# A change to a kernel

A Trainium2 kernel in raw Bass. Each change is traced through the code before it is run; then its result is given, and at the end why.

## The inputs

From the reference program:

~~~python
D_MODEL = 2048
BATCH = 1
SEQ = 256
DEPTH = 2
N_MEM = 256
EPS = 1e-6
N_EVEN = (DEPTH + 1) // 2
N_ODD = DEPTH // 2
SB_HEADS = 4
SB_HEAD_DIM = 256
SB_WIDTH = SB_HEADS * SB_HEAD_DIM
SB_BLOCK = 128
SB_MASK_VALUE = -1e4
POOL_WINDOWS = (2, 4, 8, 16)
POOL_GROUPS = len(POOL_WINDOWS)
POOL_WIDTH = D_MODEL - SB_WIDTH
POOL_GROUP_DIM = POOL_WIDTH // POOL_GROUPS
EVEN_IN = 3 * SB_WIDTH + POOL_WIDTH
GLA_HEADS = 4
GLA_KEY_DIM = D_MODEL // 2
GLA_VAL_DIM = D_MODEL
GLA_HK = GLA_KEY_DIM // GLA_HEADS
GLA_HV = GLA_VAL_DIM // GLA_HEADS
GLA_GATE_RANK = 16
GLA_GATE_NORMALIZER = 16.0
GLA_CHUNK = 64
ODD_IN = 2 * GLA_KEY_DIM + 2 * GLA_VAL_DIM + GLA_GATE_RANK
X_HEADS = 4
X_HEAD_DIM = D_MODEL // X_HEADS
D_FF = -(-8 * D_MODEL // (3 * 256)) * 256
kernel_name = "stickbreak_pool_gla_hybrid_trunk"
F32 = jnp.float32
_drawn_inputs = setup_inputs
def setup_inputs(seed: int = 0) -> dict:
    key = jax.random.key(seed)
    ks = jax.random.split(key, 20)
    def nrm(k, shape, fan_in):
        return jax.random.normal(k, shape, F32) * (fan_in ** -0.5)
    D = D_MODEL
    return {
        "x": jax.random.normal(ks[0], (BATCH, SEQ, D), F32),
        "mem": jax.random.normal(ks[1], (BATCH, N_MEM, D), F32),
        "norms": 1.0 + 0.1 * jax.random.normal(ks[2], (DEPTH, 6, D), F32),
        "mem_norm": 1.0 + 0.1 * jax.random.normal(ks[3], (D,), F32),
        "even_w_in": nrm(ks[4], (N_EVEN, D, EVEN_IN), D),
        "pool_w": nrm(ks[5], (N_EVEN, POOL_GROUPS, POOL_GROUP_DIM, POOL_GROUP_DIM), POOL_GROUP_DIM),
        "pool_scale": 1.0 + 0.1 * jax.random.normal(ks[6], (N_EVEN, POOL_WIDTH), F32),
        "even_w_out": nrm(ks[7], (N_EVEN, D, D), D),
        "odd_w_in": nrm(ks[8], (N_ODD, D, ODD_IN), D),
        "gla_gate_w": nrm(ks[9], (N_ODD, GLA_GATE_RANK, GLA_KEY_DIM), GLA_GATE_RANK),
        "gla_gate_b": 0.1 * jax.random.normal(ks[10], (N_ODD, GLA_KEY_DIM), F32),
        "gla_gnorm": 1.0 + 0.1 * jax.random.normal(ks[11], (N_ODD, GLA_HV), F32),
        "odd_w_out": nrm(ks[12], (N_ODD, GLA_VAL_DIM, D), GLA_VAL_DIM),
        "xattn_wq": nrm(ks[13], (DEPTH, D, D), D),
        "xattn_wk": nrm(ks[14], (DEPTH, D, D), D),
        "xattn_wv": nrm(ks[15], (DEPTH, D, D), D),
        "xattn_wo": nrm(ks[16], (DEPTH, D, D), D),
        "ffn_w_gate": nrm(ks[17], (DEPTH, D, D_FF), D),
        "ffn_w_up": nrm(ks[18], (DEPTH, D, D_FF), D),
        "ffn_w_down": nrm(ks[19], (DEPTH, D_FF, D), D_FF),
    }
def setup_inputs(seed=0):
    import zlib
    import numpy as np
    out = dict(_drawn_inputs(seed))
    spreads = {}
    factors = {}
    for name, (base, spread) in spreads.items():
        noise = np.random.default_rng([zlib.crc32(name.encode()), seed]).standard_normal(out[name].shape)
        drawn = base * np.exp(spread * noise) if base else spread * noise
        out[name] = __import__('jax').numpy.asarray(drawn.astype(out[name].dtype))
    for name, factor in factors.items():
        out[name] = (out[name] * factor).astype(out[name].dtype)
    return out
~~~

## The kernel

This version passes the check below. Parts that the changes do not touch are left out, as marked.

~~~python
from collections import namedtuple
from contextlib import ExitStack
import concourse.bass as bass
from concourse import mybir
F32 = mybir.dt.float32
F32R = mybir.dt.float32r
ALU = mybir.AluOpType
ACT = mybir.ActivationFunctionType
AX_X = mybir.AxisListType.X
P = 128
NB = 512
EPS = 1e-6
MASKED = -1e4
CHUNK = 2048
W_SLOTS = 4
HALF = CHUNK // 2
WIDE = 5
WORK = 4
SUMMED = 11
B11, B12, B22, B21 = 0, 1, 2, 3
Strip = namedtuple("Strip", "c n g a u")
def build(nc, x, mem, norms, mem_norm, even_w_in, pool_w, pool_scale, even_w_out, odd_w_in, gate_w,
          gate_b, gnorm, odd_w_out, wq, wk, wv, wo, w_gate, w_up, w_down, out):
    T, D = x.shape
    MT = T // P
# ... lines 26 to 34 left out
    XH, XD = 4, D // 4
    assert (T, D, MT, KT, LAYERS) == (256, 2048, 2, 16, 2) and FF % NB == 0
    plan = {}
    at = {"c": 0, "n": 0, "g": 0, "a": 0, "u": 0, "r": 0, "rf": 0}
# ... lines 39 to 63 stand in the diff
        at["r"] += rounds if taken else 1
        at["rf"] += rounds
    stage("vec", rounds=1)
    stage("mem_norm", rounds=2)
# ... lines 68 to 70 left out
    for l in range(LAYERS):
# ... lines 72 to 96 left out
        stage(f"x_out{l}", (False, True))
        stage(f"pre_ff{l}", rounds=2)
        stage(f"gu{l}", (False,) + (True,) * (STRIPS - 1), rounds=STRIPS, taken=False)
        stage(f"down{l}", (True, True), sets=SETS)
# ... lines 101 to 113 stand in the diff
        return 32 * (SPILLS.index(name) + 1)
    def back_count(name):
        return 16 * (RELOADS.index(name) + 1)
    def turn_counts(name, i):
        pl, k = (plan["gla_qk_end"], 0) if name == "gla_qk" and i else (plan[name], i)
# ... lines 119 to 121 left out
    def strip_of(name, i=0):
        return plan[name]["strips"][i]
    def sums_used(name, i):
        return strip_of(name, i).c + 6 + W_SLOTS
    def cut(w, s):
        return w.rearrange("(s k p) n -> s p k n", s=4, p=P)[s]
    with ExitStack() as ctx:
        cursor = [(nc.sbuf_base + 31) // 32 * 32]
        def place(name, shape, dt, offset):
            return nc.alloc_sbuf_tensor_at(name, [P] + shape, dt, offset=offset)
# ... lines 132 to 138 left out
        def sem(name):
            return ctx.enter_context(nc.semaphore(name))
        KB = 1024
        wide = [sb(f"wide{k}", [CHUNK]) for k in range(WIDE)]
        w_hi = sb("w_hi", [W_SLOTS, CHUNK], F32R)
# ... lines 144 to 149 left out
        stage_at = cursor[0]
        nat = sb("nat", [2, MT, NB])
        area = cursor[0]
        cursor[0] += 56 * KB
        pre_gain = place("pre_gain", [D], F32, stage_at)
        gain = place("gain", [D], F32, area + 48 * KB)
# ... lines 156 to 183 left out
        pw = place("pw", [4, 2, 256], F32, area + 8 * KB)
        gv = place("gv", [MT, D], F32, area + 16 * KB)
        gr = place("gr", [MT, D], F32, area + 32 * KB)
        qi = place("qi", [8, NCH, CH], F32, area + 32 * KB)
        ki = place("ki", [8, NCH, CH], F32, area + 40 * KB)
        gb = place("gb", [8, NCH, CH], F32, area + 48 * KB)
# ... lines 190 to 204 stand in the diff
        tri = sb("tri", [P])
        ones = sb("ones", [P])
        vec_rows = sb("vec_rows", [P])
        vec = sb("vec", [32])
# ... lines 209 to 228 left out
        ps = ctx.enter_context(nc.psum_tensor("ps", [P, 8, NB], F32))
# ... lines 230 to 232 left out
        add_done = sem("add_done")
        snap = sem("snap")
        snaps_added = sem("snaps_added")
        prod_done = sem("prod_done")
        mid_taken = sem("mid_taken")
        sums_done = sem("sums_done")
        sums_hi = sem("sums_hi")
        sums_ready = sem("sums_ready")
        x_kept = sem("x_kept")
        x_back = sem("x_back")
        hi_done = sem("hi_done")
        lo_done = sem("lo_done")
        w_used = sem("w_used")
        m0_done = sem("m0_done")
        bank_free = [sem(f"bank_free{i}") for i in range(8)]
# ... lines 248 to 265 left out
        part_done = sem("part_done")
# ... lines 267 to 271 left out
        h_done = sem("h_done")
        x_done = sem("x_done")
        hi_ev = sem("hi_ev")
# ... lines 275 to 280 stand in the diff
        z_masked = sem("z_masked")
        l_done = sem("l_done")
        sp_done = sem("sp_done")
# ... lines 284 to 309 left out
        def stepper(eng, s):
            n = [0]
            def then(ins):
                n[0] += 1
                ins.then_inc(s, 1)
                eng.wait_ge(s, n[0])
# ... lines 316 to 322 left out
        def last_quad(st, chunks=None):
# ... lines 324 to 334 left out
        def _(sp):
            def load(n, src):
# ... lines 337 to 344 left out
                if n >= WIDE:
                    summed, count = slot_free[n - WIDE]
# ... lines 347 to 351 left out
            def strip(st, w0, col0, w1, col1):
                order = [(q, s) for q in range(2) for s in range(4)]
                if st.g is not None:
                    order = [(0, 0), (1, 0), (1, 1), (0, 1), (0, 2), (0, 3), (1, 2), (1, 3)]
# ... lines 356 to 370 left out
            for l in range(LAYERS):
                if l == 0:
                    strips("sb_qk", even_w_in)
                    strips("sb_vu", even_w_in, 2 * SBW)
                    strips("mix_out0", even_w_out)
                else:
                    strips("gla_qk", odd_w_in)
                    strips("gla_v", odd_w_in, 2 * GH * GK)
                    strips("gla_r", odd_w_in, 2 * GH * GK + GH * GV)
                    strips("mix_out1", odd_w_out)
                strips(f"xq{l}", wq[l])
                strips(f"x_out{l}", wo[l])
# ... lines 383 to 389 stand in the diff
                        load(st.n + k, w_down[l].rearrange("(s k p) n -> s p k n", k=4, p=P)[s][:, :, col:col + NB])
            for i, (m, cols) in enumerate(out_parts):
                sp.wait_ge(x_final, i + 1)
# ... lines 393 to 395 left out
        def _(pool):
            then = stepper(pool, pool_step)
            def load_gain(row):
                pool.dma_start(gain[:], row.partition_broadcast(P)).then_inc(gain_in, 16)
# ... lines 400 to 425 left out
            def reload_x(kept, used):
                pool.wait_ge(x_kept, kept_count(kept))
                pool.wait_ge(w_used, used)
                pool.dma_start(xres[:].rearrange("p m n -> p (m n)"), x_dram).then_inc(x_back, 16)
# ... lines 430 to 461 left out
            for l in range(LAYERS):
# ... lines 463 to 489 left out
                pool.wait_ge(h_done, 2 * NORMS.index(f"pre_x{l}") + 2)
                pool.dma_start(kx[:].rearrange("p k t -> p (k t)"), kv_dram[l, 0]).then_inc(kv_in, 16)
                spill_x(2 * (3 * l + 1))
                pool.wait_ge(w_used, sums_used(f"xq{l}", 1))
                pool.dma_start(vx[:].rearrange("p m n -> p (m n)"), kv_dram[l, 1]).then_inc(kv_in, 16)
                pool.wait_ge(pv_done, 8 * (l + 1))
                load_pre_gain(norms[l, 4])
                load_gain(norms[l, 3])
# ... lines 498 to 507 stand in the diff
                    roots([0, 1], rst)
                    nc.gpsimd.memset(gate_raw[0:96, :], 0.0).then_inc(gate_zero, 1)
                    pool.wait_ge(gate_zero, 1)
# ... lines 511 to 517 left out
        def _(act):
            then = stepper(act, act_step)
            act.dma_start(vec_rows[0:8, :], pool_scale.rearrange("(k p) -> k p", p=P)).then_inc(small_in, 16)
            act.dma_start(vec_rows[8:16, :], gate_b.rearrange("(k p) -> k p", p=P)).then_inc(small_in, 16)
            def landed(n):
                act.wait_ge(wide_full[n % WIDE], 16 * (n // WIDE + 1))
                return wide[n % WIDE][:]
            def hi(c, src):
                act.wait_ge(w_used, c + 1)
                nc.scalar.activation(w_hi[:, c % W_SLOTS, :], src, ACT.Copy).then_inc(hi_done, 2)
# ... lines 528 to 536 left out
            nothing = lambda: None
            def lead(st, before_1=nothing, before_3=nothing, before_2=nothing):
                if st.g is None:
                    split(st, 0)
                    before_1()
                    split(st, 1)
                    split(st, 2)
                    before_3()
                    split(st, 3)
                    return
                hi(st.c, landed(st.n + B11))
                before_1()
                act.wait_ge(add_done, 4 * st.g + 1)
                hi(st.c + 1, w_sum[:, (st.c + 1) % W_SLOTS, :])
                before_2()
                act.wait_ge(add_done, 4 * st.g + 3)
                hi(st.c + 2, wide[(st.n + B11) % WIDE][:])
                before_3()
                hi(st.c + 3, landed(st.n + B21))
# ... lines 556 to 562 left out
            def by_token(scale, m):
                return 1.0 if scale is None else scale[:, m:m + 1]
            def rest11(st, q_sb, p5_sb, reuse=(), before_5=nothing, before_9=nothing, scale=None, at_end=nothing,
# ... lines 566 to 570 left out
                before_8()
                snap_5(st)
                split_wide(8)
                before_9()
# ... lines 575 to 601 stand in the diff
                for m in range(MT):
                    if m == 0:
                        act.wait_ge(m0_done, st.a + 1)
                        for f in free:
                            act.wait_ge(*f)
                    else:
                        act.wait_ge(w_used, st.c + 9 + W_SLOTS)
                    nc.scalar.activation(dsts[m], ps[:, m, :], func, scale=by_token(scale, m)).then_inc(bank_free[m], 1)
            def token_hi(name):
                s_sum, s_hi, _ = sums_of(name)
                act.wait_ge(sums_done, SUM_STAGES.index(name) + 1)
                if name in KEPT:
                    act.wait_ge(x_kept, kept_count(name))
                nc.scalar.activation(s_hi[:], s_sum[:], ACT.Copy).then_inc(sums_hi, 1)
# ... lines 616 to 618 left out
            def round_transposes(name, m, chunks=(0,) * 4):
                pl = plan[name]
                for b in range(4):
                    if chunks[b]:
                        act.wait_ge(w_used, chunks[b] + W_SLOTS)
# ... lines 624 to 646 left out
            def transposed(name, dst, nxt, before_5=nothing, second=nothing, scale=None, pre=None, at_lead=nothing,
# ... lines 648 to 652 left out
                for i, st in enumerate(pl["strips"]):
# ... lines 654 to 661 left out
                    def reuse(q, i=i):
# ... lines 663 to 802 left out
            for l in range(LAYERS):
# ... lines 804 to 954 left out
                gu = pl["strips"]
                def silu(i):
                    for m in range(MT):
# ... lines 958 to 963 left out
                        if i < 2:
                            act.wait_ge(bank_free[2 + m], gu[i].u + 1)
                        else:
                            act.wait_ge(prod_done, l * 2 * (STRIPS - 1) + 2 * (i - 2) + m + 1)
                        nc.scalar.activation(nat[:, 1, m, :], ps[:, m, :], ACT.Silu, scale=by_token(rst, m))\
                            .then_inc(bank_free[m], 1)
                def take_mid(i):
                    for b in range(WORK, 8):
                        act.wait_ge(work_full[b], pl["rf"] + i + 1)
                    nc.scalar.activation(mid[:, 4 * i:4 * i + 4, :], ps[:, WORK:8, 0:T], ACT.Copy)\
                        .then_inc(mid_taken, 1)
                rest8(gu[0], late, lambda: (act.wait_ge(rstd_done, roots_until(f"pre_ff{l}")), silu(0)))
                lead(gu[1], before_2=lambda: token_hi(f"gu{l}"))
                for i in range(1, STRIPS):
# ... lines 978 to 980 left out
                    if i < STRIPS - 1:
                        lead(gu[i + 1], lambda: silu(i))
                d0, d1 = plan[f"down{l}"]["strips"]
                def first_tiles():
                    act.wait_ge(w_used, sums_used(f"gu{l}", STRIPS - 1))
# ... lines 986 to 999 stand in the diff
                        .then_inc(mid_hi, 1)
                def take_raw(q):
                    for m in range(MT):
                        if m == 0:
                            act.wait_ge(m0_done, d0.a + q + 1)
# ... lines 1005 to 1028 stand in the diff
                lead(d0, lambda: silu(STRIPS - 1), before_2=lambda: token_hi(f"down{l}"))
                rest_down(0)
# ... lines 1031 to 1036 stand in the diff
                    for m in range(MT):
                        square_parts(m, last[m], hx)
        @block.vector
        def _(dve):
            then = stepper(dve, dve_step)
            def src_of(n):
                return wide[n % WIDE][:]
            def split(st, s, halves=None):
# ... lines 1045 to 1049 left out
                for h in halves:
                    part = slice(h * HALF, (h + 1) * HALF)
                    dve.wait_ge(hi_done, 2 * c + h + 1)
# ... lines 1053 to 1055 left out
            def lo(c, src):
                dve.wait_ge(hi_done, 2 * (c + 1))
                nc.vector.tensor_tensor(w_lo[:, c % W_SLOTS, :], src, w_hi[:, c % W_SLOTS, :].bitcast(F32),
                                        ALU.subtract).then_inc(lo_done, 2)
            def add(out, a, b):
                nc.vector.tensor_tensor(out, a, b, ALU.add).then_inc(add_done, 1)
            def loaded(n):
                dve.wait_ge(wide_full[n % WIDE], 16 * (n // WIDE + 1))
            nothing = lambda: None
            def lead(st, before_1=nothing, before_3=nothing, before_2=nothing, second=nothing):
                if st.g is None:
                    split(st, 0)
                    before_1()
                    split(st, 1)
                    split(st, 2)
                    before_3()
                    split(st, 3)
                    return
                c, g = st.c, st.g
                b11, b12, b22, b21 = (src_of(st.n + k) for k in range(4))
                lo(c, b11)
                before_1()
                loaded(st.n + B11)
                loaded(st.n + B12)
                dve.wait_ge(w_used, c + 2)
                add(w_sum[:, (c + 1) % W_SLOTS, :], b11, b12)
                loaded(st.n + B22)
                dve.wait_ge(add_done, 4 * g + 1)
                add(b12, b22, b12)
                dve.wait_ge(add_done, 4 * g + 2)
                add(b11, b12, b11)
                before_2()
                lo(c + 1, w_sum[:, (c + 1) % W_SLOTS, :])
                second()
                lo(c + 2, b11)
                before_3()
                lo(c + 3, b21)
# ... lines 1093 to 1100 left out
            def rest11(st, before_5=nothing, before_7=nothing, before_9=nothing):
                c, g = st.c, st.g
                b11, b12, b22, b21 = (src_of(st.n + k) for k in range(4))
# ... lines 1104 to 1150 left out
            def token_lo(name):
                s_sum, s_hi, s_lo = sums_of(name)
                dve.wait_ge(sums_hi, SUM_STAGES.index(name) + 1)
                nc.vector.tensor_tensor(s_lo[:], s_sum[:], s_hi[:].bitcast(F32), ALU.subtract)\
                    .then_inc(sums_ready, 1)
# ... lines 1156 to 1455 left out
            for l in range(LAYERS):
# ... lines 1457 to 1653 left out
                gu = pl["strips"]
                def times_up(m):
                    dve.wait_ge(bank_free[m], gu[0].u + 2)
                    if m == 0:
                        dve.wait_ge(m0_done, gu[0].a + 2)
                    else:
                        dve.wait_ge(w_used, gu[0].c + 8 + W_SLOTS)
# ... lines 1661 to 1663 left out
                def gather(i, taken=False):
# ... lines 1665 to 1667 left out
                    for m, up in enumerate((q_sb, p5_sb)):
                        dve.wait_ge(bank_free[m], gu[i].u + 2)
                        dve.wait_ge(bank_free[2 + m], gu[i].u + 2)
                        nc.vector.scalar_tensor_tensor(out=nat[:, 0, m, :], in0=up[:], scalar=rst[:, m:m + 1],
                                                       in1=nat[:, 1, m, :], op0=ALU.mult, op1=ALU.mult)\
                            .then_inc(prod_done, 1)
                first_sums, other_sums = token_adds(f"gu{l}")
                rest8(gu[0], nothing, other_sums, lambda: (first_sums(), late()))
                lead(gu[1], before_3=lambda: times_up(1), before_2=lambda: (token_lo(f"gu{l}"), times_up(0)))
                for i in range(1, STRIPS):
                    rest11(gu[i])
                    if i < STRIPS - 1:
# ... lines 1680 to 1694 stand in the diff
                    dve.wait_ge(mid_hi, set_count(l, i, s))
                    nc.vector.tensor_tensor(act_lo[:, slot:slot + 4, :], mid[:, 8 + 4 * s:12 + 4 * s, :],
                                            act_hi[:, slot:slot + 4, :].bitcast(F32), ALU.subtract).then_inc(mid_lo, 1)
# ... lines 1698 to 1728 stand in the diff
                last_gu = STRIPS - 1
                lead(d0, before_3=lambda: gather(last_gu, True), before_2=lambda: token_lo(name),
                     second=lambda: right_banks(gu[last_gu], (q_sb[:], p5_sb[:])))
                rest_down(0)
                lead(d1)
# ... lines 1734 to 1740 left out
                for m in range(MT):
                    for b, n, _ in last[m]:
# ... lines 1743 to 1746 left out
                        else:
                            nc.vector.tensor_scalar(var[:, m:m + 1], ssq_part[:, m, 3:4], 1.0 / D, part[:, m:m + 1],
                                                    ALU.mult, ALU.add).then_inc(var_done, 1)
# ... lines 1750 to 1761 left out
        def _(pe):
# ... lines 1763 to 1765 left out
            def mm(dst, lhs, rhs, start=True, stop=True, loose=False):
                return nc.tensor.matmul(dst, lhs, rhs, start=start, stop=stop, skip_group_check=loose)
# ... lines 1768 to 1771 left out
            def emptied(b, pl, k=0):
                pe.wait_ge(bank_free[b], pl["r"] + k + 1)
# ... lines 1774 to 1778 left out
            def quad_by_tile(st, q, ready=None, transpose_m=None, at_end=None):
                c, use = st.c + 4 * q, st.u + 1
# ... lines 1781 to 1798 left out
            def quad(st, q, after_first=None, ready=None):
                c, use = st.c + 4 * q, st.u + 1
# ... lines 1801 to 1818 left out
            def product(c, lhs, bank, start=False, lhs_lo=None):
                for a, w in ((lhs[0], w_hi), (lhs[1], w_hi), (lhs[0], w_lo)):
                    pe.wait_ge(lo_done if w is w_lo else hi_done, 2 * (c + 1))
                    if a is lhs[1] and lhs_lo is not None:
                        pe.wait_ge(*lhs_lo)
                    for k in range(4):
                        cols = slice(k * NB, (k + 1) * NB)
                        ins = mm(ps[:, bank, :], a[:, k, :], w[:, c % W_SLOTS, cols], start, True, True)
                        start = False
                return ins
            def tokens(k, m):
                part = (slice(None), slice(k, k + 4), slice(m * P, (m + 1) * P))
                return act_hi[part], act_lo[part]
            def strip11(st, name, after_0=None, after_3=None, after_9=None, after_6=None, after_7=None, at_end=None):
# ... lines 1833 to 1839 left out
                for j in range(7, SUMMED):
                    q, k = (j - 7) // 2, 8 + 4 * ((j - 7) % 2)
                    ins = product(c + j, tokens(k, 0), 2 * q)
                    if j % 2 == 0:
                        ins.then_inc(m0_done, 1)
                    product(c + j, tokens(k, 1), 2 * q + 1).then_inc(w_used, 1)
                    if j == 7 and after_7 is not None:
# ... lines 1847 to 1854 stand in the diff
                    for j in range(4):
                        q, (k, ready) = j // 2, sets[j % 2]
                        lhs_lo = None
                        if m == 1 and j == 3 and at_end is not None:
                            at_end(0)
                        if m == 0 and j == 2:
                            pe.wait_ge(snaps_added, added)
                        if m == 0 and q == 0 and ready is not None:
                            pe.wait_ge(mid_hi, ready)
                            lhs_lo = (mid_lo, ready)
                        ins = product(c + j, tokens(k, m), 2 * q + m, lhs_lo=lhs_lo)
                        if m:
# ... lines 1867 to 1895 stand in the diff
                    pe.wait_ge(bank_free[2 * q + m], use)
                for k in range(4):
                    b = WORK + 2 * q + k // 2
# ... lines 1899 to 1921 left out
            def opening(name, source, turned):
                pl, src = plan[name], plan[source]
                def ready(s, m):
# ... lines 1925 to 1938 left out
            def output(name, nxt, opened=False, ready=None):
                first, second = plan[name]["strips"]
# ... lines 1941 to 1973 left out
            for l in range(LAYERS):
# ... lines 1975 to 2155 left out
                gu = pu["strips"]
                def transpose_mid(i):
                    for m in range(MT):
                        if i == 0:
                            pe.wait_ge(bank_free[2 + m], gu[0].u + 2)
                        else:
                            pe.wait_ge(prod_done, l * 2 * (STRIPS - 1) + 2 * (i - 1) + m + 1)
                    if i:
                        pe.wait_ge(mid_taken, l * STRIPS + i)
# ... lines 2165 to 2174 left out
                for i in range(1, STRIPS):
                    strip11(gu[i], f"gu{l}", after_3=lambda: transpose_mid(i - 1))
                for i, st in enumerate(plan[f"down{l}"]["strips"]):
                    if i == 0:
                        pe.wait_ge(mid_hi, SET_ROUNDS * l + 1)
# ... lines 2180 to 2193 stand in the diff
                        continue
                    for j in range(4):
                        q, (k, ready) = j // 2, last_sets[j % 2]
                        pe.wait_ge(mid_hi, ready)
                        ins = product(st.c + DOWN - 4 + j, tokens(k, 0), 2 * q, lhs_lo=(mid_lo, ready))
                        if j % 2:
                            ins.then_inc(m0_done, 1)
                        product(st.c + DOWN - 4 + j, tokens(k, 1), 2 * q + 1).then_inc(w_used, 1)
# ... lines 2202 to 2216 left out
        args.append(ap[0] if name in _FIRST_ONLY else ap)
# ... lines 2218 to 2222 left out
~~~

## The check

Each version is built for the chip and then run in the instruction-level simulator with its race detector on. The run must end, and the outputs must be finite and agree with the reference within bounds. A version can fail by a data race, a semaphore race, a deadlock, NaN or inf, wrong values, a read of memory that it has not written, or a refusal by the build. The simulator fills memory that was never written with NaN and refuses most reads of bytes that still belong to an earlier tile.

## Change 1, to the kernel above

~~~diff
--- before.py
+++ after.py
@@ -39,25 +39,42 @@
     slot_free = []
     STRIPS = FF // NB
     SETS = (FT - 8) // 4
-    DOWN = 7 + 2 * SETS
+    SECOND = (0, 1)
+    BEFORE_B = 3
+    B_CHUNK, B_LOAD = 7 + 2 * BEFORE_B, 4 + 2 * BEFORE_B
+    DOWN_LOADS = 4 + 2 * SETS
+    DOWN = DOWN_LOADS + 6
+    SET_ORDER = tuple(range(2, 2 + BEFORE_B)) + SECOND + tuple(range(2 + BEFORE_B, SETS))
     def set_chunks(s):
+        if s < 2 + BEFORE_B:
+            return 3 + 2 * s, 4 + 2 * s
         if s < SETS - 2:
-            return 7 + 2 * s, 8 + 2 * s
+            return B_CHUNK + 7 + 2 * (s - 2 - BEFORE_B), B_CHUNK + 8 + 2 * (s - 2 - BEFORE_B)
         return DOWN - 2 - SETS + s, DOWN - SETS + s
+    def down_load(chunk):
+        return chunk - 3 if chunk < B_CHUNK else chunk - 6
+    def second_group(st):
+        return st._replace(c=st.c + B_CHUNK, n=st.n + B_LOAD, g=st.g + 1)
     def stage(name, seven=(), rounds=0, sets=None, taken=True, uses=0):
         pl = plan[name] = dict(at, strips=[])
         for summed in seven:
             st = Strip(at["c"], at["n"], at["g"] if summed else None, at["a"], at["u"])
             pl["strips"].append(st)
-            for k in range(8 if sets is None else 4 + 2 * sets):
+            for k in range(8 if sets is None else DOWN_LOADS):
                 if summed and k == B11:
                     slot_free.append((1, 4 * st.g + 4))
+                elif sets is not None and k == B_LOAD + B11:
+                    slot_free.append((1, 4 * second_group(st).g + 4))
+                elif sets is not None and k >= B_LOAD:
+                    slot_free.append((0, 2 * (st.c + {B12: B_CHUNK + 4, B22: B_CHUNK + 5, B21: B_CHUNK + 6}.get(
+                        k - B_LOAD, k + 6) + 1)))
                 else:
                     chunk = {B12: 4, B22: 5, B21: 6}.get(k, k + 3) if summed else k
                     slot_free.append((0, 2 * (st.c + chunk + 1)))
-            at["c"] += (SUMMED if summed else 8) if sets is None else 7 + 2 * sets
-            at["n"] += 8 if sets is None else 4 + 2 * sets
-            at["g"] += 1 if summed else 0
+            at["c"] += (SUMMED if summed else 8) if sets is None else DOWN
+            at["n"] += 8 if sets is None else DOWN_LOADS
+            at["g"] += (1 if summed else 0) if sets is None else 2
+            at["r"] += 0 if sets is None else 1
             at["a"] += 2
             at["u"] += 1
         at["u"] += uses
@@ -101,13 +118,16 @@
     TURNS = ["pre_x0", "pre_ff0", "pre_mix1", "pre_x1", "pre_ff1"]
     NORMS = [f"{n}{l}" for l in range(LAYERS) for n in ("pre_mix", "pre_x", "pre_ff")]
     POSTS = [f"{n}{l}" for l in range(LAYERS) for n in ("mix_out", "x_out", "down")]
-    SUM_STAGES = ["mk0", "sb_qk", "xq0", "x_out0", "gu0", "down0", "gla_qk", "mix_out1", "xq1", "x_out1", "gu1", "down1"]
+    SUM_STAGES = ["mk0", "sb_qk", "xq0", "x_out0", "gu0", "down0", "second0", "gla_qk", "mix_out1",
+                  "xq1", "x_out1", "gu1", "down1", "second1"]
     ADDED = ["x_out0", "down0", "down0", "gla_qk", "mix_out1", "x_out1", "down1", "down1"]
     SET_ROUNDS = 1 + 2 * SETS
     def set_slot(i, s):
-        return 0 if (i, s) == (1, SETS - 1) else 8 + 4 * ((SETS * i + s) % 2)
+        return 0 if (i, s) == (1, SETS - 1) else (12, 8)[s] if s in SECOND else 8 + 4 * (s % 2)
     def set_count(l, i, s):
-        return SET_ROUNDS * l + 1 + SETS * i + s + 1
+        return SET_ROUNDS * l + 1 + SETS * i + SET_ORDER.index(s) + 1
+    def added_by(name, i):
+        return 2 * (ADDED.index(name) + i + 1)
     SPILLS = ["x_out0", "gu0", "gla_qk", "x_out1", "gu1"]
     RELOADS = ["x_out0", "gu0", "gla_qk", "mix_out1", "x_out1", "gu1"]
     def kept_count(name):
@@ -190,15 +210,22 @@
         qd = place("qd", [3, 8, CH], F32, area + 48 * KB)
         gate_u = place("gate_u", [8, T], F32, area + 32 * KB)
         mid = place("mid", [FT, T], F32, area)
+        raw = place("raw", [MT, 2 * NB], F32, area)
+        def left_of(i, m):
+            return nat[:, 0, m, :] if i else raw[:, 0, m * NB:(m + 1) * NB]
         token_sums = {}
         for where, base, sum_at in (("x", xres_at, xres_at), ("v", area + 32 * KB, area + 32 * KB),
                                     ("kept", xres_at, area + 16 * KB)):
             token_sums[where] = (place(f"s_sum_{where}", [4, 4, P], F32, sum_at),
                                  place(f"s_hi_{where}", [4, 4, P], F32R, base + 8 * KB),
                                  place(f"s_lo_{where}", [4, 4, P], F32R, base))
+        token_sums["second"] = (place("s_sum_second", [4, 4, P], F32, area + 48 * KB),
+                                place("s_hi_second", [4, 4, P], F32R, stage_at),
+                                place("s_lo_second", [4, 4, P], F32R, area + 48 * KB))
         KEPT = ("gu0", "gla_qk", "gu1")
         def sums_of(name):
-            return token_sums["v" if name[:2] == "xq" else "kept" if name in KEPT else "x"]
+            return token_sums["v" if name[:2] == "xq" else "kept" if name in KEPT
+                              else "second" if name[:6] == "second" else "x"]
         q_sb = place("q_sb", [NB], F32, area + 44 * KB)
         p5_sb = place("p5_sb", [NB], F32, area + 46 * KB)
         ident = sb("ident", [P])
@@ -275,6 +302,7 @@
         mid_hi = sem("mid_hi")
         mid_lo = sem("mid_lo")
         raw_scaled = sem("raw_scaled")
+        merged = sem("merged")
         x_left = sem("x_left")
         h_left = sem("h_left")
         z_done = sem("z_done")
@@ -383,7 +411,10 @@
                 for i, st in enumerate(plan[f"gu{l}"]["strips"]):
                     strip(st, w_gate[l], i * NB, w_up[l], i * NB)
                 for i, st in enumerate(plan[f"down{l}"]["strips"]):
-                    order = [(0, 0), (1, 0), (1, 1), (0, 1)] + [(q, 2 + s) for s in range(SETS - 2) for q in range(2)] + \
+                    blocks = lambda s: [(0, s), (1, s), (1, s + 1), (0, s + 1)]
+                    in_turn = lambda sets: [(q, 2 + s) for s in sets for q in range(2)]
+                    order = blocks(0) + in_turn(range(2, 2 + BEFORE_B)) + blocks(2) + \
+                        in_turn(range(2 + BEFORE_B, SETS - 2)) + \
                         [(q, 2 + s) for q in range(2) for s in (SETS - 2, SETS - 1)]
                     for k, (q, s) in enumerate(order):
                         col = (2 * i + q) * NB
@@ -498,10 +529,11 @@
                 reload_x(f"x_out{l}", sums_used(f"x_out{l}", 1))
                 turn_roots()
                 spill_x(2 * (3 * l + 2))
+                reload_x(f"gu{l}", sums_used(f"down{l}", 1))
+                pool.wait_ge(w_used, strip_of(f"down{l}", 1).c + B_CHUNK + 6 + W_SLOTS)
                 load_gain(norms[l, 5])
-                reload_x(f"gu{l}", sums_used(f"down{l}", 1))
                 if l < LAYERS - 1:
-                    pool.wait_ge(raw_scaled, MT)
+                    pool.wait_ge(merged, 4 * (2 * l + 2))
                     load_pre_gain(norms[l + 1, 0])
                     roots([0, 1])
                     spill_x(6)
@@ -575,27 +607,28 @@
                 split_wide(9)
                 split_wide(10)
                 at_end()
-            def snap_5(st):
+            def snap_5(st, b=0):
                 act.wait_ge(w_used, st.c + 5 + W_SLOTS)
                 act.wait_ge(snap, 5 * st.g + 4)
-                nc.scalar.activation(ps[:, 1, :], ps[:, 3, :], ACT.Copy, scale=-1.0).then_inc(snap, 1)
-            def seven(st, q_sb, p5_sb, reuse=(), before_5=nothing, scale=None):
+                nc.scalar.activation(ps[:, b + 1, :], ps[:, b + 3, :], ACT.Copy, scale=-1.0).then_inc(snap, 1)
+            def seven(st, q_sb, p5_sb, reuse=(), before_5=nothing, scale=None, b=0, use=None):
                 c, g = st.c, st.g
+                use = st.u + 1 if use is None else use
                 act.wait_ge(w_used, c + 1 + W_SLOTS)
-                act.wait_ge(bank_free[1], st.u + 1)
-                nc.scalar.activation(ps[:, 1, :], ps[:, 0, :], ACT.Copy, scale=-1.0).then_inc(snap, 1)
+                act.wait_ge(bank_free[b + 1], use)
+                nc.scalar.activation(ps[:, b + 1, :], ps[:, b, :], ACT.Copy, scale=-1.0).then_inc(snap, 1)
                 act.wait_ge(add_done, 4 * g + 2)
                 hi(c + 4, wide[(st.n + B12) % WIDE][:])
                 before_5()
                 act.wait_ge(w_used, c + 2 + W_SLOTS)
                 for free in reuse:
                     act.wait_ge(*free)
-                nc.scalar.activation(p5_sb, ps[:, 2, :], ACT.Copy, scale=by_token(scale, 1)).then_inc(snap, 1)
+                nc.scalar.activation(p5_sb, ps[:, b + 2, :], ACT.Copy, scale=by_token(scale, 1)).then_inc(snap, 1)
                 hi(c + 5, landed(st.n + B22))
                 act.wait_ge(w_used, c + 3 + W_SLOTS)
-                act.wait_ge(bank_free[3], st.u + 1)
-                nc.scalar.activation(ps[:, 3, :], ps[:, 1, :], ACT.Copy).then_inc(snap, 1)
-                nc.scalar.activation(q_sb, ps[:, 1, :], ACT.Copy, scale=by_token(scale, 0)).then_inc(snap, 1)
+                act.wait_ge(bank_free[b + 3], use)
+                nc.scalar.activation(ps[:, b + 3, :], ps[:, b + 1, :], ACT.Copy).then_inc(snap, 1)
+                nc.scalar.activation(q_sb, ps[:, b + 1, :], ACT.Copy, scale=by_token(scale, 0)).then_inc(snap, 1)
                 act.wait_ge(add_done, 4 * g + 4)
                 hi(c + 6, wide[(st.n + B21) % WIDE][:])
             def left_banks(st, dsts, func=ACT.Copy, free=(), scale=None):
@@ -986,14 +1019,18 @@
                     nc.scalar.activation(act_hi[:, 0:8, :], mid[:, 0:8, :], ACT.Copy).then_inc(mid_hi, 1)
                 def round_set(i, s):
                     st, slot = (d0, d1)[i], set_slot(i, s)
-                    if slot == 0:
+                    if s in (2, 3) and i == 0:
+                        act.wait_ge(w_used, gu[STRIPS - 1].c + SUMMED + W_SLOTS)
+                    elif s in (2, 3):
+                        act.wait_ge(w_used, d0.c + set_chunks((SETS - 1, SETS - 2)[s - 2])[1] + 1 + W_SLOTS)
+                    elif s in SECOND:
+                        act.wait_ge(w_used, st.c + set_chunks((3, 4)[s])[1] + 1 + W_SLOTS)
+                    elif s in (5, 6):
+                        act.wait_ge(w_used, st.c + B_CHUNK + (1, 7)[s - 5] + W_SLOTS)
+                    elif slot == 0:
                         act.wait_ge(w_used, st.c + 7 + W_SLOTS)
-                    elif s >= 2:
+                    else:
                         act.wait_ge(w_used, st.c + set_chunks(s - 2)[1] + 1 + W_SLOTS)
-                    elif i:
-                        act.wait_ge(w_used, d0.c + set_chunks(SETS - 2 + s)[1] + 1 + W_SLOTS)
-                    else:
-                        act.wait_ge(w_used, gu[STRIPS - 1].c + SUMMED + W_SLOTS)
                     if (i, s) == (0, SETS - 1):
                         act.wait_ge(mid_taken, STRIPS * (l + 1))
                     nc.scalar.activation(act_hi[:, slot:slot + 4, :], mid[:, 8 + 4 * s:12 + 4 * s, :], ACT.Copy)\
@@ -1005,24 +1042,45 @@
                         else:
                             act.wait_ge(w_used, d0.c + DOWN - 2 + 2 * q + W_SLOTS)
                         bank = ps[:, 2 * q + m, :]
-                        nc.scalar.activation(nat[:, q, m, :], bank, ACT.Copy)
+                        nc.scalar.activation(raw[:, m, q * NB:(q + 1) * NB], bank, ACT.Copy)
                         nc.scalar.activation(bank, bank, ACT.Square, accum_out=ssq_part[:, m, q:q + 1])\
                             .then_inc(bank_free[2 * q + m], 1)
                 def rest_down(i):
                     st = (d0, d1)[i]
-                    c = st.c
-                    seven(st, q_sb[:], p5_sb[:], ((prod_done, 2 * (STRIPS - 1) * (l + 1)),))
-                    hi(c + 7, landed(st.n + 4))
+                    c, second = st.c, second_group(st)
+                    high = lambda j: hi(c + j, landed(st.n + down_load(j)))
+                    free = plan[f"down{l}"]["r"] + i + 1
+                    reuse = (merged, 4 * (2 * l + 1)) if i else (prod_done, 2 * (STRIPS - 1) * (l + 1))
+                    seven(st, q_sb[:], p5_sb[:], (reuse,))
+                    high(7)
                     snap_5(st)
-                    round_set(i, 0)
-                    for j in range(8, DOWN):
-                        hi(c + j, landed(st.n + j - 3))
-                        if i == 0 and j == 9:
-                            take_mid(STRIPS - 1)
-                            act.wait_ge(mid_taken, STRIPS * (l + 1))
-                            for b in range(WORK, 8):
-                                act.sem_inc(bank_free[b], 1)
-                        for s in range(1, SETS):
+                    round_set(i, 2)
+                    high(8)
+                    high(9)
+                    if i == 0:
+                        take_mid(STRIPS - 1)
+                        act.wait_ge(mid_taken, STRIPS * (l + 1))
+                        for b in range(WORK, 8):
+                            act.sem_inc(bank_free[b], 1)
+                        token_hi(f"second{l}")
+                    round_set(i, 3)
+                    high(10)
+                    high(11)
+                    round_set(i, 4)
+                    high(12)
+                    lead(second, before_1=lambda: round_set(i, 0), before_3=lambda: round_set(i, 1))
+                    seven(second, q_sb[:], p5_sb[:], ((snaps_added, added_by(f"down{l}", i)),), b=WORK, use=free)
+                    high(B_CHUNK + 7)
+                    snap_5(second, WORK)
+                    round_set(i, 5)
+                    for j in range(B_CHUNK + 8, DOWN):
+                        high(j)
+                        if j == B_CHUNK + 8:
+                            act.wait_ge(w_used, second.c + 7 + W_SLOTS)
+                            for m in range(MT):
+                                nc.scalar.activation(left_of(i, m), ps[:, WORK + m, :], ACT.Copy)\
+                                    .then_inc(bank_free[WORK + m], 1)
+                        for s in range(6, SETS):
                             if j == (set_chunks(s)[0] if s < SETS - 1 else (DOWN - 2, DOWN - 3)[i]):
                                 round_set(i, s)
                 first_tiles()
@@ -1031,6 +1089,7 @@
                 lead(d1, before_1=lambda: take_raw(0), before_3=lambda: take_raw(1))
                 rest_down(1)
                 last = last_quad(d1, DOWN)
+                act.wait_ge(raw_scaled, MT * (l + 1))
                 if l < LAYERS - 1:
                     late = turn(strip_of("gla_qk"), last, f"pre_mix{l + 1}", True)
                 else:
@@ -1680,15 +1739,14 @@
                         lead(gu[i + 1], before_3=lambda: gather(i))
                 d0, d1 = plan[f"down{l}"]["strips"]
                 name = f"down{l}"
-                s_sum = sums_of(name)[0]
                 def mid_tokens(k, m):
                     return mid[:, k:k + 4, m * P:(m + 1) * P]
-                def mid_sums():
-                    dve.wait_ge(w_used, sums_used(f"gu{l}", STRIPS - 1))
-                    nc.vector.tensor_tensor(s_sum[:, 2, :, :], mid_tokens(0, 1), mid_tokens(4, 1), ALU.subtract)
-                    then(nc.vector.tensor_tensor(s_sum[:, 3, :, :], mid_tokens(0, 1), mid_tokens(0, 0), ALU.subtract))
-                    then(nc.vector.tensor_tensor(s_sum[:, 0, :, :], mid_tokens(0, 0), s_sum[:, 2, :, :], ALU.subtract))
-                    nc.vector.tensor_tensor(s_sum[:, 1, :, :], mid_tokens(4, 0), s_sum[:, 0, :, :], ALU.subtract)\
+                def mid_sums(which, k):
+                    s_sum = sums_of(which)[0]
+                    nc.vector.tensor_tensor(s_sum[:, 2, :, :], mid_tokens(k, 1), mid_tokens(k + 4, 1), ALU.subtract)
+                    then(nc.vector.tensor_tensor(s_sum[:, 3, :, :], mid_tokens(k, 1), mid_tokens(k, 0), ALU.subtract))
+                    then(nc.vector.tensor_tensor(s_sum[:, 0, :, :], mid_tokens(k, 0), s_sum[:, 2, :, :], ALU.subtract))
+                    nc.vector.tensor_tensor(s_sum[:, 1, :, :], mid_tokens(k + 4, 0), s_sum[:, 0, :, :], ALU.subtract)\
                         .then_inc(sums_done, 1)
                 def set_lo(i, s):
                     slot = set_slot(i, s)
@@ -1698,31 +1756,67 @@
                 def scaled_raw(m):
                     for q in range(2):
                         dve.wait_ge(bank_free[2 * q + m], d1.u + 1)
-                    quads = lambda t: t.rearrange("p (q n) -> p q n", n=NB)
-                    nc.vector.tensor_tensor(quads(y[:, m, 0:HALF]), nat[:, :, m, :], quads(gain[:, 0:HALF]), ALU.mult)\
+                    nc.vector.tensor_tensor(y[:, m, 0:HALF], raw[:, m, :], gain[:, 0:HALF], ALU.mult)\
                         .then_inc(raw_scaled, 1)
+                def merge_right(second, i):
+                    use = plan[name]["r"] + i + 2
+                    dve.wait_ge(snap, 5 * second.g + 5)
+                    nc.vector.tensor_tensor(p5_sb[:], ps[:, 7, :], p5_sb[:], ALU.add).then_inc(bank_free[7], 1)
+                    dve.wait_ge(w_used, second.c + 6 + W_SLOTS)
+                    nc.vector.tensor_tensor(q_sb[:], ps[:, 6, :], q_sb[:], ALU.add).then_inc(bank_free[6], 1)
+                    dve.wait_ge(bank_free[7], use)
+                    nc.vector.tensor_tensor(ps[:, 3, :], ps[:, 3, :], p5_sb[:], ALU.add).then_inc(merged, 1)
+                    dve.wait_ge(bank_free[6], use)
+                    nc.vector.tensor_tensor(ps[:, 2, :], ps[:, 2, :], q_sb[:], ALU.add).then_inc(merged, 1)
+                def merge_left(second, i):
+                    dve.wait_ge(w_used, second.c + 8 + W_SLOTS)
+                    for m in range(MT):
+                        dve.wait_ge(bank_free[WORK + m], plan[name]["r"] + i + 2)
+                        nc.vector.tensor_tensor(ps[:, m, :], ps[:, m, :], left_of(i, m), ALU.add).then_inc(merged, 1)
+                def add_b21(st):
+                    dve.wait_ge(add_done, 4 * st.g + 3)
+                    add(src_of(st.n + B21), src_of(st.n + B11), src_of(st.n + B21))
+                    for k, load in ((4, B12), (5, B22), (6, B21)):
+                        lo(st.c + k, src_of(st.n + load))
                 def rest_down(i):
                     st = (d0, d1)[i]
-                    c, g = st.c, st.g
-                    b11, b12, b22, b21 = (src_of(st.n + k) for k in range(4))
-                    dve.wait_ge(add_done, 4 * g + 3)
-                    add(b21, b11, b21)
-                    lo(c + 4, b12)
-                    lo(c + 5, b22)
-                    lo(c + 6, b21)
-                    lo(c + 7, src_of(st.n + 4))
-                    set_lo(i, 0)
+                    second = second_group(st)
+                    low = lambda j: lo(st.c + j, src_of(st.n + down_load(j)))
+                    add_b21(st)
+                    low(7)
+                    set_lo(i, 2)
                     snaps_to_banks(st, q_sb[:], p5_sb[:])
-                    for j in range(8, DOWN):
-                        lo(c + j, src_of(st.n + j - 3))
-                        for s in range(1, SETS):
+                    low(8)
+                    if i == 0:
+                        mid_sums(f"second{l}", 8)
+                    low(9)
+                    set_lo(i, 3)
+                    low(10)
+                    low(11)
+                    set_lo(i, 4)
+                    low(12)
+                    def first_four():
+                        set_lo(i, 0)
+                        if i == 0:
+                            token_lo(f"second{l}")
+                    lead(second, before_2=first_four, before_3=lambda: set_lo(i, 1))
+                    add_b21(second)
+                    low(B_CHUNK + 7)
+                    set_lo(i, 5)
+                    merge_right(second, i)
+                    low(B_CHUNK + 8)
+                    merge_left(second, i)
+                    for j in range(B_CHUNK + 9, DOWN):
+                        low(j)
+                        for s in range(6, SETS):
                             if j == (set_chunks(s)[0] if s < SETS - 1 else (DOWN - 2, DOWN - 3)[i]):
                                 set_lo(i, s)
-                        if i and j in (11, 13):
-                            if j == 11:
+                        if i and j in (DOWN - 5, DOWN - 3):
+                            if j == DOWN - 5:
                                 gain_ready()
-                            scaled_raw((j - 11) // 2)
-                mid_sums()
+                            scaled_raw((j - DOWN + 5) // 2)
+                dve.wait_ge(w_used, sums_used(f"gu{l}", STRIPS - 1))
+                mid_sums(name, 0)
                 dve.wait_ge(mid_hi, SET_ROUNDS * l + 1)
                 nc.vector.tensor_tensor(act_lo[:, 0:8, :], mid[:, 0:8, :], act_hi[:, 0:8, :].bitcast(F32), ALU.subtract)\
                     .then_inc(mid_lo, 1)
@@ -1847,8 +1941,6 @@
                         after_7()
                     if j == 9 and after_9 is not None:
                         after_9()
-            def added_by(name, i):
-                return 2 * (ADDED.index(name) + i + 1)
             def by_tile(st, chunks, sets, added, at_end):
                 c = st.c + chunks - 4
                 for m in range(MT):
@@ -1867,29 +1959,33 @@
                             ins.then_inc(w_used, 1)
                         elif j % 2:
                             ins.then_inc(m0_done, 1)
-            def seven(st, name, after_0=None, after_3=None, lhs_lo=None):
+            def seven(st, name, after_0=None, after_3=None, lhs_lo=None, b=0, use=None, halves=(0, 4), ready_3=()):
                 c, snaps = st.c, 5 * st.g
                 _, s_hi, s_lo = sums_of(name)
+                use = st.u + 1 if use is None else use
+                k0, k1 = halves
                 def sums(t):
                     return s_hi[:, t, :, :], s_lo[:, t, :, :]
-                pe.wait_ge(bank_free[0], st.u + 1)
-                product(c, tokens(0, 0), 0, True, lhs_lo).then_inc(w_used, 1)
+                pe.wait_ge(bank_free[b], use)
+                product(c, tokens(k0, 0), b, True, lhs_lo).then_inc(w_used, 1)
                 if after_0 is not None:
                     after_0()
-                pe.wait_ge(bank_free[2], st.u + 1)
+                pe.wait_ge(bank_free[b + 2], use)
                 n_sums = SUM_STAGES.index(name) + 1
                 pe.wait_ge(sums_hi, n_sums)
-                product(c + 1, sums(2), 2, True, (sums_ready, n_sums)).then_inc(w_used, 1)
+                product(c + 1, sums(2), b + 2, True, (sums_ready, n_sums)).then_inc(w_used, 1)
                 pe.wait_ge(snap, snaps + 1)
-                product(c + 2, sums(0), 1).then_inc(w_used, 1)
-                product(c + 3, tokens(4, 0), 0).then_inc(w_used, 1)
+                product(c + 2, sums(0), b + 1).then_inc(w_used, 1)
+                for ready in ready_3:
+                    pe.wait_ge(*ready)
+                product(c + 3, tokens(k1, 0), b).then_inc(w_used, 1)
                 if after_3 is not None:
                     after_3()
                 pe.wait_ge(snap, snaps + 3)
-                product(c + 4, sums(3), 3).then_inc(w_used, 1)
-                product(c + 5, sums(1), 2).then_inc(w_used, 1)
+                product(c + 4, sums(3), b + 3).then_inc(w_used, 1)
+                product(c + 5, sums(1), b + 2).then_inc(w_used, 1)
                 pe.wait_ge(snap, snaps + 5)
-                product(c + 6, tokens(4, 1), 1).then_inc(w_used, 1)
+                product(c + 6, tokens(k1, 1), b + 1).then_inc(w_used, 1)
             def transpose_quad(name, i, q):
                 use, turns = plan[name]["strips"][i].u + 2, turn_counts(name, i)[0]
                 for m in range(MT):
@@ -2180,14 +2276,34 @@
                     seven(st, f"down{l}", after_3=None if i else lambda: transpose_mid(STRIPS - 1),
                           lhs_lo=None if i else (mid_lo, SET_ROUNDS * l + 1))
                     added = added_by(f"down{l}", i)
-                    for s in range(SETS - 2):
+                    def chunks_of(s):
                         k, ready = set_slot(i, s), set_count(l, i, s)
                         pe.wait_ge(mid_hi, ready)
                         for q in range(2):
-                            if s == 0 and q == 1:
+                            c = st.c + set_chunks(s)[q]
+                            if s == 2 and q == 1:
                                 pe.wait_ge(snaps_added, added)
-                            product(st.c + 7 + 2 * s + q, tokens(k, 0), 2 * q, lhs_lo=(mid_lo, ready))
-                            product(st.c + 7 + 2 * s + q, tokens(k, 1), 2 * q + 1).then_inc(w_used, 1)
+                            if (s, q) == (2 + BEFORE_B, 1):
+                                pe.wait_ge(merged, 4 * (2 * l + i) + 2)
+                            if (s, q) == (3 + BEFORE_B, 0):
+                                pe.wait_ge(merged, 4 * (2 * l + i) + 4)
+                            product(c, tokens(k, 0), 2 * q, lhs_lo=(mid_lo, ready))
+                            product(c, tokens(k, 1), 2 * q + 1).then_inc(w_used, 1)
+                    for s in range(2, 2 + BEFORE_B):
+                        chunks_of(s)
+                    first, other = (set_count(l, i, s) for s in SECOND)
+                    pe.wait_ge(mid_hi, first)
+                    if i == 0:
+                        for b in (WORK + 1, WORK + 3):
+                            emptied(b, plan[f"down{l}"])
+                            pe.wait_ge(hi_done, 2 * (second_group(st).c + 1))
+                            mm(ps[:, b, :], tokens(set_slot(0, 0), 0)[0][:, 0, :],
+                               w_hi[:, second_group(st).c % W_SLOTS, 0:NB], True, True, True)
+                    seven(second_group(st), f"second{l}", lhs_lo=(mid_lo, first), b=WORK,
+                          use=plan[f"down{l}"]["r"] + i + 1, halves=tuple(set_slot(i, s) for s in SECOND),
+                          ready_3=((mid_hi, other), (mid_lo, other)))
+                    for s in range(2 + BEFORE_B, SETS - 2):
+                        chunks_of(s)
                     last_sets = [(set_slot(i, s), set_count(l, i, s)) for s in (SETS - 2, SETS - 1)]
                     if i:
                         by_tile(st, DOWN, last_sets, added, next_norm("pre_mix1") if l < LAYERS - 1 else None)
~~~

### Trace

1. The hunks, in order.
- Plan: `B_CHUNK`, `B_LOAD`, `DOWN_LOADS`, `DOWN`, `SET_ORDER`, `set_chunks`, `slot_free`, and the `g` and `r` counts.
- Names: `SUM_STAGES` gains `second0/1`; `set_slot`, `set_count`; `added_by` moves up.
- SBUF: `raw` over `mid`, `left_of`, `s_sum_second`/`s_lo_second` over `gain`, `s_hi_second` over `nat`. New semaphore `merged`.
- SP: order of the `w_down` loads.
- Pool: `load_gain` moves behind a `w_used` wait; `load_pre_gain` waits on `merged`.
- ACT: `seven`/`snap_5` take a bank base; `round_set`, `take_raw`, `rest_down` change; a `raw_scaled` wait is added.
- DVE: `mid_sums`, `merge_right`, `merge_left`, `add_b21`, `rest_down`.
- PE: `seven` is parametrised; a second seven runs in banks 4-7 with priming matmuls.

2. Constants. D_FF = 5632, so FT = 44, STRIPS = 11, SETS = 9. Then `B_CHUNK` = 13, `B_LOAD` = 10, `DOWN_LOADS` = 22, `DOWN` = 28. Chunks: set 2 → 7,8; 3 → 9,10; 4 → 11,12; second group 13..19; 5 → 20,21; 6 → 22,23; 7 → 24,26; 8 → 25,27. All 28 are covered once. `down_load` gives 7→4, 12→9, 20→14, 27→21, and the group takes 10..13.

3. Load order: `blocks(0)` 4, sets 2-4 6, `blocks(2)` 4, sets 5-6 4, last 4: 22. Block 2+s matches `mid[8+4s]`. `blocks(2)` yields (0,2),(1,2),(1,3),(0,3), which is B11,B12,B22,B21. Releases: load 10 on `add_done` 4(g+1)+4; 11,12,13 on chunks 17,18,19; 14 on chunk 20. With five slots, load 13 needs load 8, chunk 11, whose low part precedes the group. Load 15 needs only the fourth add. No cycle.

4. Are activation slots overwritten early? Order and slots: 2(8), 3(12), 4(8), 0(12), 1(8), 5(12), 6(8), 7(12), 8(8, or 0 in strip 1). Set 0 waits for chunk 10, the last of set 3; set 1 for chunk 12, the last of set 4. Set 5 waits `B_CHUNK + 1`: set 0 is last read by `tokens(k0, 0)` at chunk 13. Set 6 waits `B_CHUNK + 7`: set 1's last read is chunk 19. Set 7 waits for chunk 21, set 8 for 23. In strip 1, set 2 waits d0 chunk 27 and set 3 chunk 26. `set_count` follows `SET_ORDER`, and ACT and DVE both round in that order, so `mid_hi` and `mid_lo` agree.

5. Bank counts. `gu` adds 1 to `r`; ACT's `sem_inc` after `take_mid` raises banks 4-7 to `r`+1 of down, the value that d0's second seven waits for. Each strip then gives one increment per work bank: 7 and 6 in `merge_right`, 4 and 5 in the left copies. DVE waits `r+i+2`; d1 waits `r+2`. The plan adds 1 per strip, so the next stage starts at the right count.

6. Are the written-bits of banks 5 and 7 set when ACT seeds them? The mid transposes cover 256 columns only. For i = 0, PE issues `mm(ps[:, b, :], ..., True, True, True)` on banks 5 and 7 over 512 columns, after `emptied`, `mid_hi` and `hi_done`. The Trainium skill (PSUM) says ScalarE writes leave bits alone and a matmul without the first flag adds where they are set. ACT's seed waits for chunk 13's `w_used`, issued after the priming; bank 7's seed waits for chunk 15. In d1 nothing has cleared either bank by then, since the starts of the sevens go only to banks 0, 2, 4 and 6.

7. Merge algebra. First group: bank 2 needs `q_sb`, bank 3 needs `p5_sb`. `merge_right` adds bank 7 to `p5_sb` and then to bank 3, and bank 6 to `q_sb` and then to bank 2; banks 4 and 5 go to 0 and 1. Bank 7 is read after `snap` 5g+5, hence after chunk 17 and after ACT's last read; bank 6 after `second.c + 6 + W_SLOTS`. The read-after-writes on `p5_sb` and `q_sb` wait on DVE's own `bank_free` increments. Each add has one PSUM input, which is legal.

8. Bank collisions. Banks 2,3 are last written at chunk 12; PE waits `merged` +2 before chunk 21. `merge_left` waits for chunk 20, and PE waits +4 before chunk 22; chunk 21 writes only 2 and 3. Per strip `merged` rises by 4, matching base 4(2l+i). This keeps banks separate in the sense of the Trainium skill's PSUM rule on two engines in one bank.

9. `q_sb`/`p5_sb` reuse: the second group waits `snaps_added` of this strip; d1's first group waits `merged` 4(2l+1); d0 waits `prod_done`. All earlier readers are finished.

10. `s_hi_second` over `nat`: `token_hi` follows `take_mid(10)`, which needs PE's transposes of the gather's output, so DVE and PE are done with `nat`. `left_of(1, m)` writes `nat` after chunk 19, while the last sums read is chunk 18. Pool's `load_pre_gain` waits `merged` 8, after those reads.

11. `s_sum_second` over `gain`: it occupies area+48..56 KB, past `mid` (44 KB) and the two 2 KB snapshots. DVE writes it with strips 2 and 3 of `mid` taken: `transpose_mid(9)` required nine taken strips before the awaited chunk. `token_lo` is in place and waits `sums_hi`, itself behind `sums_done`. The new gain is loaded only after d1's chunk 18, the last `s_lo_second` read. The printed gain user is DVE itself.

12. `raw` over `mid[0:8]`: readers are `first_tiles`, `mid_sums(name, 0)` and the `act_lo` subtraction, all required by PE before chunk 19. d1 reads `mid[8:]` only. `take_raw` overwrites `left_of(0)` after `m0_done`, which follows PE's `merged` wait. Does the turn clobber `raw`? ACT waits `raw_scaled` MT*(l+1). Pool loads for the next layer are left out and not guessed.

13. Deadlock? ACT's `token_hi` on `second` waits DVE's `mid_sums`, after `low(8)`; high(8) is already issued. ACT's left copies wait chunk 19, whose halves and `snap` 5 precede. DVE's `merge_left` waits chunk 20 (set 5, issued) and these copies. DVE's gain wait at j = 23 needs Pool, which waits chunk 18 and the kept x; no Pool wait returns to j = 23, since `merged` 8 is reached before it. `round_set(0, 8)` at j = 26 waits chunk 23, while PE stalls only at 25. No circle.

14. Weighing. No fault is found. The riskiest access is ACT's seeding of banks 5 and 7 under PE accumulation, closed by the priming `mm` and `bank_free`; next is the turn's writes over `raw`, closed by the new `raw_scaled` wait. The residual doubt lies in unprinted users of the reused area. The forecast is that the version passes.

Verdict before the run: it passes the check (chance of passing: 83 in 100).

### Result

The version passed the check. It also gave the right result on a Trainium2 chip.

## Why change 1 passed

A near version failed with a data race:

~~~text
RaceCondition: Single-core race (core 0)
WRITE(y_76) without proper synchronization with prior op READ(raw_99) which is DVE instruction #820, but this WRITE is only synchronized with DVE instructions through #819.
Prior Instruction I-6738 : DVE TensorTensor wait:S[bank_free3]>=33 out=[dt.float32@y_76_set+2048:[[4096, 128], [1, 1024]]] in=[dt.float32@raw_99_set+1024:[[2048, 128], [1, 1024]], dt.float32@gain_62_set:[[2048, 128], [1, 1024]]] op=AluOpType.mult  update:S[raw_scaled]++1
[cut]
~~~

From that version to this one:

~~~diff
--- before.py
+++ after.py
@@ -1090,4 +1090,5 @@
                 rest_down(1)
                 last = last_quad(d1, DOWN)
+                act.wait_ge(raw_scaled, MT * (l + 1))
                 if l < LAYERS - 1:
                     late = turn(strip_of("gla_qk"), last, f"pre_mix{l + 1}", True)
@@ -2293,4 +2294,10 @@
                     first, other = (set_count(l, i, s) for s in SECOND)
                     pe.wait_ge(mid_hi, first)
+                    if i == 0:
+                        for b in (WORK + 1, WORK + 3):
+                            emptied(b, plan[f"down{l}"])
+                            pe.wait_ge(hi_done, 2 * (second_group(st).c + 1))
+                            mm(ps[:, b, :], tokens(set_slot(0, 0), 0)[0][:, 0, :],
+                               w_hi[:, second_group(st).c % W_SLOTS, 0:NB], True, True, True)
                     seven(second_group(st), f"second{l}", lhs_lo=(mid_lo, first), b=WORK,
                           use=plan[f"down{l}"]["r"] + i + 1, halves=tuple(set_slot(i, s) for s in SECOND),
~~~

The easiest place to break is the new home of `raw`, in `area`, which holds d0's output, the first half of each output row, until DVE scales it. `scaled_raw(m)` reads `raw[:, m, :]` and writes `y[:, m, 0:HALF]`, then increments `raw_scaled`. ACT's queue continues after `rest_down(1)` into the code that ends the layer.

The passing version puts `act.wait_ge(raw_scaled, MT * (l + 1))` there. With MT = 2 the waits are for 2 and 4, that is, both reads of each layer.

The near version lacked this line. Its message names a write to `y_76` against DVE instruction #820, a multiply that reads `raw_99_set+1024`, the m = 1 row; the writer was synchronised only through #819. The cut message does not name the writing engine. It is likely ACT writing y's later columns over `raw`, since the wait that differs is on ACT; y's placement is left out. The deciding rule, from the message, is that a write must be ordered after the prior read of the same bytes.

The near version also lacked the priming `mm` on banks 5 and 7. Whether its written bits would have gone wrong is not shown by the message. In this version the `mm` sets them, and seeds and adds follow it by `w_used`. PE's later products into banks 0 to 3 wait for the merges through `merged`.

The trace in hindsight. The forecast was right. Step 12 decided it: "ACT waits `raw_scaled` MT*(l+1)", the very line the near version lacked. Step 6 closed the other differing lines, the priming of banks 5 and 7.

Step 4 is false in one place: "8 for 23" holds only in strip 0. In strip 1 `set_slot` gives 0 and the wait is `st.c + 7 + W_SLOTS`, so set 8 waits for chunk 6, the last read of slots 0 to 7 by the first group.

Step 12 left Pool's next-layer loads open, and step 14 the unprinted users of the reused area. The simulator pass settles them for the checker, and the chip run gave the right result.

To carry over. When a result buffer is moved into memory that another engine later writes under another name, check that the later writer waits for the count of the last read, not only for the event that produced the data.
